# A change to a kernel

A Trainium2 kernel in Tile. Each change is traced through the code before it is run; then its result is given, and at the end why.

## The inputs

From the reference program:

~~~python
D_MODEL = 1024
BATCH = 1
SEQ = 1024
DEPTH = 2
HEAD_DIM = 64
N_FOX_HEADS = D_MODEL // (2 * HEAD_DIM)
N_RET_HEADS = D_MODEL // (2 * HEAD_DIM)
FOX_WIDTH = N_FOX_HEADS * HEAD_DIM
RET_WIDTH = N_RET_HEADS * HEAD_DIM
MIX_WIDTH = FOX_WIDTH + RET_WIDTH
D_FF = -(-8 * D_MODEL // (3 * 128)) * 128
CONV_WIDTH = 3
PLE_DIM = 256
Q_BLOCK = 128
RET_CHUNK = 128
ROPE_BASE = 10000.0
NORM_EPS = 1e-6
GN_EPS = 1e-5
IN_SIZES = (FOX_WIDTH, FOX_WIDTH, FOX_WIDTH, N_FOX_HEADS, RET_WIDTH, RET_WIDTH, RET_WIDTH, RET_WIDTH)
IN_WIDTH = sum(IN_SIZES)
SPLIT_POINTS = tuple(int(v) for v in np.cumsum(IN_SIZES)[:-1])
kernel_name = "hymba_fox_retnet_convffn_ple"
_drawn_inputs = setup_inputs
def setup_inputs(seed: int = 0) -> dict:
    key = jax.random.key(seed)
    ks = jax.random.split(key, 16)
    nrm = jax.random.normal
    f32 = jnp.float32
    return {
        'x': nrm(ks[0], (BATCH, SEQ, D_MODEL), f32),
        'p': nrm(ks[1], (DEPTH, BATCH, SEQ, PLE_DIM), f32),
        'attn_norm_w': 1.0 + 0.05 * nrm(ks[2], (DEPTH, D_MODEL), f32),
        'w_in': nrm(ks[3], (DEPTH, D_MODEL, IN_WIDTH), f32) * D_MODEL ** -0.5,
        'forget_bias': 2.0 + 0.1 * nrm(ks[4], (DEPTH, N_FOX_HEADS), f32),
        'w_out': nrm(ks[5], (DEPTH, MIX_WIDTH, D_MODEL), f32) * MIX_WIDTH ** -0.5,
        'ffn_norm_w': 1.0 + 0.05 * nrm(ks[6], (DEPTH, D_MODEL), f32),
        'w_up': nrm(ks[7], (DEPTH, D_MODEL, 2 * D_FF), f32) * D_MODEL ** -0.5,
        'conv_w': nrm(ks[8], (DEPTH, CONV_WIDTH, D_FF), f32) * CONV_WIDTH ** -0.5,
        'conv_b': 0.01 * nrm(ks[9], (DEPTH, D_FF), f32),
        'w_down': nrm(ks[10], (DEPTH, D_FF, D_MODEL), f32) * D_FF ** -0.5,
        'ple_norm_w': 1.0 + 0.05 * nrm(ks[11], (DEPTH, D_MODEL), f32),
        'w_ple_gate': nrm(ks[12], (DEPTH, D_MODEL, D_MODEL), f32) * D_MODEL ** -0.5,
        'w_ple_proj': nrm(ks[13], (DEPTH, PLE_DIM, D_MODEL), f32) * PLE_DIM ** -0.5,
        'final_norm_w': 1.0 + 0.05 * nrm(ks[14], (D_MODEL,), f32),
    }
def setup_inputs(seed=0):
    import zlib
    import numpy as np
    out = dict(_drawn_inputs(seed))
    spreads = {}
    factors = {'forget_bias': 87.504, 'conv_b': 8.0, 'ple_norm_w': 5.422}
    for name, (base, spread) in spreads.items():
        noise = np.random.default_rng([zlib.crc32(name.encode()), seed]).standard_normal(out[name].shape)
        drawn = base * np.exp(spread * noise) if base else spread * noise
        out[name] = __import__('jax').numpy.asarray(drawn.astype(out[name].dtype))
    for name, factor in factors.items():
        out[name] = (out[name] * factor).astype(out[name].dtype)
    return out
~~~

## The kernel

This version passes the check below.

~~~python
from contextlib import ExitStack
import numpy as np
import concourse.bass as bass
import concourse.tile as tile
from concourse import mybir
from concourse._compat import with_exitstack
F32 = mybir.dt.float32
F32R = mybir.dt.float32r
AF = mybir.ActivationFunctionType
ALU = mybir.AluOpType
AX = mybir.AxisListType
PSUM = bass.MemoryType.PSUM
DRAM = bass.MemoryType.DRAM
DEPTH = 2
D = 1024
T = 1024
P = 128
KC = D // P
NB = T // P
HD = 64
NH = 8
DFF = 2816
FC = DFF // P
PLE = 256
EPS = 1e-6
GN_EPS = 1e-5
BIG = 1e30
FVW = 264
PIECES = ((0,512),(512,512))
NW_ATTN, NW_FFN, NW_PLE, NW_FINAL = 0, 1, 2, 6
@with_exitstack
def trunk(ctx, tc, ap):
    nc = tc.nc
    const = ctx.enter_context(tc.tile_pool(name="const", bufs=1))
    sb = ctx.enter_context(tc.tile_pool(name="sb", bufs=1))
    ps = ctx.enter_context(tc.tile_pool(name="ps", bufs=1, space=PSUM))
    dr = ctx.enter_context(tc.tile_pool(name="dr", bufs=2, space=DRAM))
    BUFS = dict(st=6, tp=5, L=4, c=3, u=16, mh=9)
    def G(tag, name, dt=F32, shape=(P, T)):
        return sb.tile(list(shape), dt, name=name, tag=tag, bufs=BUFS[tag])
    def dpsum():
        return ps.tile([P, T], F32, name="d", tag="d", bufs=2)
    def spsum():
        return ps.tile([P, 512], F32, name="s", tag="s", bufs=4)
    def hb(name, dt=F32):
        return sb.tile([P, 512], dt, name=name, tag="hb", bufs=4)
    def small(name, shape, dt=F32, bufs=2):
        return sb.tile(list(shape), dt, name=name, tag=name, bufs=bufs)
    def cload(name, shape, src):
        t = const.tile(list(shape), F32, name=name)
        nc.sync.dma_start(t, src)
        return t
    def split(dst_hi, dst_lo, src, eng=None):
        nc.scalar.copy(dst_hi, src)
        (eng or nc.vector).tensor_tensor(dst_lo, src, dst_hi.bitcast(F32), op=ALU.subtract)
    def split_scaled(dst_hi, dst_lo, src, scale):
        nc.scalar.activation(dst_hi, src, AF.Copy, scale=scale)
        nc.vector.scalar_tensor_tensor(dst_lo, src, scale, dst_hi.bitcast(F32), op0=ALU.mult, op1=ALU.subtract)
    def load_w(src, kk, width, eng):
        raw = sb.tile([P, kk, width], F32, name="wr", tag="wr", bufs=2)
        nc.sync.dma_start(raw, src)
        hi = sb.tile([P, kk, width], F32R, name="wh", tag="wh", bufs=2)
        lo = sb.tile([P, kk, width], F32R, name="wl", tag="wl", bufs=2)
        split(hi, lo, raw, eng)
        return hi, lo
    def weight_order():
        V, G_ = nc.vector, nc.gpsimd
        for l in range(DEPTH):
            qk = lambda j: (ap["wqk"][l, j], KC, P, G_)
            tm = lambda j: [(ap["wtm"][l, j, i], 4, 256, G_) for i in range(2)]
            fv0 = [(ap["wfv"][l][i], 4, FVW, G_) for i in range(2)]
            yield from [qk(0), qk(4)] + fv0 + [qk(1), qk(5), qk(2), qk(6)] + tm(0) + [qk(3), qk(7)]
            yield from tm(1) + [qk(8), qk(12)] + tm(3) + [qk(9), qk(13), qk(10), qk(14)] + tm(2) + tm(4) + [qk(11), qk(15)]
            yield from [(ap["wproj"][l, i], 8, P, V) for i in range(2)]
            yield from [(ap["wout"][l, m], KC, P, V) for m in range(KC)]
            for kind, at in ffn_order:
                if kind == "up":
                    yield from [(ap["wup"][l, at], KC, P, V), (ap["wup"][l, FC + at], KC, P, V)]
                else:
                    rows = ap["wdown"][l, at[0] * P:(at[-1] + 1) * P, :].rearrange("(o p) n -> p o n", p=P)
                    cols = D // len(at)
                    yield from [(rows[:, :, i * cols:(i + 1) * cols], len(at), cols, V) for i in range(len(at))]
            for _ in range(len(PIECES) if l + 1 == DEPTH else 1):
                yield from [(ap["wgate"][l, m], KC, P, G_ if m % 2 else V) for m in range(KC)]
    groups = [[2 * g, 2 * g + 1] for g in range(FC // 2)]
    ffn_order = []
    for j in range(FC):
        ffn_order.append(("up", j))
        late = FC - 1 if j >= FC - 2 else j
        if late % 2 == 0 and j:
            ffn_order.append(("down", groups[j // 2 - 1]))
    ffn_order += [("down", g) for g in groups[-2:]]
    order = weight_order()
    ahead = []
    def fetch():
        for spec in order:
            ahead.append(load_w(*spec))
            return
    def weights():
        fetch()
        return ahead.pop(0)
    def mm_fm(outs, whi, wlo, xhi, xlo, start, stop):
        for x, s in ((xhi, start), (xlo, False)):
            for h in range(2):
                nc.tensor.matmul(outs[h], whi, x[:, h * 512:(h + 1) * 512], start=s, stop=False)
        for h in range(2):
            nc.tensor.matmul(outs[h], wlo, xhi[:, h * 512:(h + 1) * 512], start=False, stop=stop)
    def g_dense_fm(w, x, got, base=0, n=KC):
        d = dpsum()
        outs = [d[:, 0:512], d[:, 512:1024]]
        for k in range(n):
            mm_fm(outs, w[0][:, base + k, :], w[1][:, base + k, :], x[k][0], x[k][1], k == 0, k == n - 1)
            yield 1.3
        got.append(d)
    def dense_fm(w, x):
        got = []
        for _ in g_dense_fm(w, x, got):
            pass
        return got[0]
    def mm_tm(o, x, b, k, hi, lo, start, stop):
        tok = slice(b * P, (b + 1) * P)
        nc.tensor.matmul(o, x[k][0][:, tok], hi, start=start, stop=False)
        nc.tensor.matmul(o, x[k][0][:, tok], lo, start=False, stop=False)
        nc.tensor.matmul(o, x[k][1][:, tok], hi, start=False, stop=stop)
    def g_dense_tm(x, evac):
        ds = [dpsum(), dpsum()]
        for i in range(2):
            hi, lo = weights()
            for b in range(NB):
                o = ds[b // 4][:, (b % 4) * 256:(b % 4 + 1) * 256]
                for k in range(4):
                    mm_tm(o, x, b, 4 * i + k, hi[:, k, :], lo[:, k, :], i == 0 and k == 0 and b % 2 == 0, i == 1 and k == 3 and b % 2 == 1)
                if i == 1 and b % 2 == 1:
                    for bb in (b - 1, b):
                        evac(bb, ds[bb // 4][:, (bb % 4) * 256:(bb % 4 + 1) * 256])
                yield 1.3
    def dense_tm_wide(x, width, evac):
        w0 = weights()
        w1 = weights()
        for b in range(NB):
            if b % 2 == 0:
                d = dpsum()
            o = d[:, (b % 2) * 512:(b % 2) * 512 + width]
            for k in range(KC):
                hi, lo = (w0, w1)[k // 4]
                mm_tm(o, x, b, k, hi[:, k % 4, :], lo[:, k % 4, :], k == 0, k == KC - 1)
            evac(b, o)
    class Stats:
        def __init__(self, width=T):
            self.ssq = None
            self.n = 0
            self.width = width
        def add(self, h, room):
            if self.ssq is None:
                self.ssq = G("c", "ssq", F32, (P, self.width))
            at = 0
            for t in room:
                n = t.shape[-1]
                c = slice(at, at + n)
                at += n
                if self.n == 0:
                    nc.scalar.activation(self.ssq[:, c], h[:, c], AF.Square)
                else:
                    nc.scalar.activation(t, h[:, c], AF.Square)
                    nc.vector.tensor_tensor(self.ssq[:, c], self.ssq[:, c], t, op=ALU.add)
            self.n += 1
        def finish(self, tag="rb"):
            nb = self.width // P
            s = spsum()
            for b in range(nb):
                nc.tensor.matmul(s[:, b:b + 1], self.ssq[:, b * P:(b + 1) * P], ones[:, 0:1], start=True, stop=True)
            rc = small("rc", [P, NB])
            nc.vector.tensor_scalar(rc[:, 0:nb], s[:, 0:nb], 1.0 / D, EPS, op0=ALU.mult, op1=ALU.add)
            nc.gpsimd.tensor_tensor(rc[:, 0:nb], rc[:, 0:nb], mhalf[:, 0:nb], op=ALU.pow)
            rb = sb.tile([P, T], F32, name="rb", tag="rb", bufs=1) if tag == "rb" else hb(tag)
            for at in range(0, nb, 4):
                w = min(4, nb - at)
                s = spsum()
                for j in range(w):
                    nc.tensor.matmul(s[:, j * P:(j + 1) * P], rc[:, at + j:at + j + 1].to_broadcast([P, P]), ident, start=True, stop=True)
                nc.scalar.copy(rb[:, at * P:(at + w) * P], s[:, 0:w * P])
            return rc, rb
    def make_u(h, scale):
        hi, lo = G("u", "uh", F32R), G("u", "ul", F32R)
        split_scaled(hi, lo, h, scale)
        return hi, lo
    nw = cload("nw", [P, 7, KC], ap["nw"])
    fetch()
    x_raw = []
    for k in range(KC):
        if k == 2:
            fetch()
        t = G("mh", "x")
        nc.sync.dma_start(t, ap["xT"][k])
        x_raw.append(t)
    ident = cload("ident", [P, P], ap["ident"])
    upper = cload("upper", [P, P], ap["upper"])
    maskf = hb("maskf")
    nc.sync.dma_start(maskf[:, 0:P], ap["mask"])
    fbias = const.tile([P, DEPTH, NH], F32, name="fbias")
    nc.sync.dma_start(fbias, ap["fbias"].unsqueeze(0).to_broadcast([P, DEPTH, NH]))
    convp = cload("convp", [P, DEPTH, FC, 4], ap["conv"])
    ones = const.tile([P, P], F32, name="ones")
    nc.gpsimd.memset(ones, 1.0)
    mhalf = const.tile([P, 16], F32, name="mhalf")
    nc.gpsimd.memset(mhalf, -0.5)
    def forget_rows(flog):
        n = NB * NH
        room = hb("fr")
        e, den, z, acc, lf2, tot2, cum = (room[:, i * n:(i + 1) * n] for i in range(7))
        x = flog.rearrange("p b h -> p (b h)")
        nc.vector.tensor_scalar(e, x, -1.0, None, op0=ALU.mult)
        nc.vector.tensor_tensor(e, e, x, op=ALU.min)
        nc.scalar.activation(e, e, AF.Exp)
        nc.vector.tensor_scalar(den, e, 2.0, None, op0=ALU.add)
        nc.vector.reciprocal(den, den)
        nc.vector.tensor_tensor(e, e, den, op=ALU.mult)
        nc.vector.tensor_tensor(z, e, e, op=ALU.mult)
        terms = [2.0 / (2 * i + 1) for i in range(9)]
        nc.vector.tensor_scalar(acc, z, terms[8], terms[7], op0=ALU.mult, op1=ALU.add)
        for i in range(6, -1, -1):
            nc.vector.tensor_tensor(acc, acc, z, op=ALU.mult)
            nc.vector.tensor_scalar(acc, acc, terms[i], None, op0=ALU.add)
        nc.vector.tensor_tensor(acc, acc, e, op=ALU.mult)
        nc.vector.scalar_tensor_tensor(lf2.rearrange("p (h b) -> p h b", h=NH), flog.rearrange("p b h -> p h b"), 0.0,
                                       acc.rearrange("p (b h) -> p h b", h=NH), op0=ALU.min, op1=ALU.subtract)
        s = spsum()
        nc.tensor.matmul(s[:, 0:n], upper, lf2, start=True, stop=True)
        nc.tensor.matmul(s[:, 128:128 + n], ones, lf2, start=True, stop=True)
        tot = tot2.rearrange("p (h b) -> p h b", h=NH)
        nc.vector.memset(tot[:, :, 0:1], 0.0)
        t3 = s[:, 128:128 + n].rearrange("p (h b) -> p h b", b=NB)
        for b in range(1, NB):
            nc.vector.tensor_tensor(tot[:, :, b:b + 1], tot[:, :, b - 1:b], t3[:, :, b - 1:b], op=ALU.add)
        nc.vector.tensor_tensor(cum, s[:, 0:n], tot2, op=ALU.add)
        s2 = spsum()
        nc.tensor.transpose(s2[0:n, 0:P], cum, ident)
        rows = small("f_r", [n, P], bufs=1)
        nc.scalar.copy(rows, s2[0:n, 0:P])
        scratch = dr.tile([NH, NB * P], F32, name="cum_rows")
        nc.sync.dma_start(scratch.rearrange("h (b t) -> (h b) t", t=P), rows)
        return scratch
    def stack_pair(qd, kd, rb):
        q = G("tp", "qs")
        nc.vector.scalar_tensor_tensor(q, qd, -(HD ** -0.5), rb, op0=ALU.mult, op1=ALU.mult)
        qh, ql = G("tp", "qh", F32R), G("tp", "ql", F32R)
        split(qh, ql, q, nc.gpsimd)
        k = G("tp", "ks")
        nc.vector.tensor_tensor(k, kd, rb, op=ALU.mult)
        kh, kl = G("tp", "kh", F32R), G("tp", "kl", F32R)
        split(kh, kl, k, nc.gpsimd)
        out = []
        halves = (slice(0, HD), slice(HD, P))
        for h in range(2):
            qq, ka, kb = G("st", "qq", F32R), G("st", "ka", F32R), G("st", "kb", F32R)
            own, oth = halves[h], halves[1 - h]
            for dst, src in ((qq[own], qh[own]), (qq[oth], ql[own]), (ka[own], kh[own]), (ka[oth], kh[own]),
                             (kb[own], kl[own]), (kb[oth], kl[own])):
                nc.sync.dma_start(dst.bitcast(F32), src.bitcast(F32))
            out.append((qq, ka, kb))
        return out
    def fox_scores(L, i, qq, ka, kb, yb):
        n = (i + 1) * P
        mn = small("mn", [P, 2], bufs=6)
        qs = slice(i * P, (i + 1) * P)
        ng = (n + 511) // 512
        for g in range(ng):
            lo, hi = g * 512, min(n, (g + 1) * 512)
            s = spsum()
            w = hi - lo
            last = hi == n
            nc.tensor.matmul(s[:, 0:w], qq[:, qs], ka[:, lo:hi], start=True, stop=False)
            nc.tensor.matmul(s[:, 0:w], qq[:, qs], kb[:, lo:hi], start=False, stop=not last)
            if last:
                nc.tensor.matmul(s[:, w - P:w], identr, maskr, start=False, stop=True)
            nc.vector.tensor_tensor_reduce(
                out=L[:, lo:hi], in0=s[:, 0:w], in1=yb[:, lo:hi], scale=1.0,
                scalar=3e38 if g == 0 else mn[:, 0:1], op0=ALU.add, op1=ALU.min, accum_out=mn[:, g:g + 1])
        sm = small("fsum", [P, 1], bufs=6)
        nc.scalar.activation(L[:, 0:n], L[:, 0:n], AF.Exp, scale=-1.0, bias=mn[:, ng - 1:ng], accum_out=sm)
        nc.vector.reciprocal(sm, sm)
        if i % 2 == 0:
            nc.scalar.activation(L[:, 0:n], L[:, 0:n], AF.Copy, scale=sm)
        else:
            nc.vector.tensor_scalar(L[:, 0:n], L[:, 0:n], sm, None, op0=ALU.mult)
    class FoxStep:
        def __init__(self, h, r, ops, yb, vst, mixed):
            self.h, self.r, self.ops, self.yb, self.vst, self.mixed = h, r, ops, yb, vst, mixed
            self.room = 1 if r < 2 else 2
            self.probs = None
            self.av = None
        def scores(self, q):
            i = 2 * self.r + q
            if q == 0:
                t = [G("L", "L") for _ in range(self.room)]
                if self.room == 1:
                    n = (i + 1) * P
                    self.probs = [t[0][:, 0:n], t[0][:, n:2 * n + P]]
                else:
                    self.probs = t
            fox_scores(self.probs[q], i, *self.ops, self.yb)
            return 0.25 + (i + 1) * 0.108
        def turn(self, kp):
            s = spsum()
            w = 512 if kp < self.r else 384
            for q in range(2):
                for kk in range(2):
                    kb = 2 * kp + kk
                    p = self.probs[q][:, kb * P:(kb + 1) * P] if kb <= 2 * self.r + q else None
                    if kb == 2 * self.r + 1:
                        if q == 1:
                            nc.tensor.transpose(s[:, 256:384], p, ident)
                    else:
                        nc.tensor.transpose(s[:, kk * 256 + q * P:kk * 256 + (q + 1) * P], p, ident)
            hi, lo = hb("pth", F32R), hb("ptl", F32R)
            nc.scalar.copy(hi[:, 0:w], s[:, 0:w])
            nc.vector.tensor_tensor(lo[:, 0:w], s[:, 0:w], hi[:, 0:w].bitcast(F32), op=ALU.subtract)
            return hi, lo
        def values(self, kp, pts):
            if kp == 0:
                self.av = spsum()
            av, vst, r, h = self.av, self.vst, self.r, self.h
            for kk in range(2):
                kb = 2 * kp + kk
                for n, pt in enumerate(pts):
                    if kb == 2 * r + 1:
                        nc.tensor.matmul(av[:, P:256], vst[:, kb, :], pt[:, 256:384], start=False, stop=n == 1)
                    else:
                        nc.tensor.matmul(av[:, 0:256], vst[:, kb, :], pt[:, kk * 256:(kk + 1) * 256],
                                         start=kb == 0 and n == 0, stop=False)
            if kp == r:
                own = slice(h * HD, (h + 1) * HD)
                oth = slice((1 - h) * HD, (2 - h) * HD)
                tmp = small("avt", [P, 256], bufs=1)
                nc.scalar.copy(tmp[own], av[oth, 0:256])
                nc.vector.tensor_tensor(self.mixed[own, r * 256:(r + 1) * 256], av[own, 0:256], tmp[own], op=ALU.add)
    def g_fox_pair(ops, vst, scratch, pair, mixed):
        steps = []
        for h in range(2):
            yb = G("c", "yb")
            nc.sync.dma_start(yb, scratch[2 * pair + h:2 * pair + h + 1, :].to_broadcast([P, T]))
            steps += [FoxStep(h, r, ops[h], yb, vst[h], mixed) for r in range(4)]
        todo = [(st, q) for st in steps for q in range(2)]
        free = BUFS["L"]
        lag = None
        for n, st in enumerate(steps):
            for kp in range(st.r + 1):
                while todo:
                    nx, q = todo[0]
                    ahead_by = steps.index(nx) - n
                    if ahead_by > 2 or (q == 0 and free < nx.room) or (ahead_by > 0 and kp * 2 + 2 < q + ahead_by):
                        break
                    todo.pop(0)
                    free -= nx.room if q == 0 else 0
                    yield nx.scores(q)
                    if ahead_by > 0:
                        break
                pts = st.turn(kp)
                yield 0.46
                if lag is not None:
                    lag[0].values(*lag[1:])
                    yield 0.44
                lag = (st, kp, pts)
            free += st.room
        lag[0].values(*lag[1:])
        yield 0.44
    def rope(d, cs, sn, dec, out):
        sw = G("tp", "sw")
        for a, b in ((0, 32), (32, 0), (64, 96), (96, 64)):
            nc.scalar.copy(sw[a:a + 32, :], d[b:b + 32, :])
        nc.vector.tensor_tensor(out, d, cs, op=ALU.mult)
        nc.vector.tensor_tensor(sw, sw, sn, op=ALU.mult)
        nc.vector.tensor_tensor(out, out, sw, op=ALU.add)
        o3 = out.rearrange("p (c i) -> p c i", i=P)
        nc.vector.tensor_tensor(o3, o3, dec.unsqueeze(1).to_broadcast([P, NB, P]), op=ALU.mult)
    def g_retention(dec, qn, kn, v, rg, mixed, tail):
        kz = [G("L", "kz0"), G("L", "kz1")]
        for h in range(2):
            r0, z0 = h * HD, (1 - h) * HD
            nc.gpsimd.memset(kz[h][z0:z0 + HD, :], 0.0)
            nc.scalar.copy(kz[h][r0:r0 + HD, :], kn[r0:r0 + HD, :])
        kt = G("tp", "kt")
        for g in range(2):
            s = spsum()
            for j in range(4):
                c = 4 * g + j
                nc.tensor.transpose(s[:, j * P:(j + 1) * P], kn[:, c * P:(c + 1) * P], ident)
            nc.scalar.copy(kt[:, g * 512:(g + 1) * 512], s)
            yield 0.46
        state = [None]
        sms = []
        y = None
        lag = 2
        def chunk(c):
            cs = slice(c * P, (c + 1) * P)
            sc = spsum()
            for h in range(2):
                nc.tensor.matmul(sc[:, h * P:(h + 1) * P], kz[h][:, cs], qn[:, cs], start=True, stop=True)
            if c < NB - 1:
                nc.tensor.matmul(sc[:, 256:384], kt[:, cs], v[:, c, :], start=True, stop=True)
                new = small("state", [P, P], bufs=4)
                if state[-1] is None:
                    nc.vector.tensor_tensor(new, sc[:, 256:384], dec[:, 2, :], op=ALU.mult)
                else:
                    nc.vector.tensor_tensor(new, sc[:, 256:384], state[-1], op=ALU.add)
                    nc.vector.tensor_tensor(new, new, dec[:, 2, :], op=ALU.mult)
                state.append(new)
            sm = small("sm", [P, 2, P], bufs=3)
            nc.vector.tensor_tensor(sm, sc[:, 0:256].rearrange("p (h i) -> p h i", h=2),
                                    upper.unsqueeze(1).to_broadcast([P, 2, P]), op=ALU.mult)
            sms.append(sm)
        def inner(c):
            nonlocal y
            if c % 4 == 0:
                y = spsum()
            yc = y[:, c % 4 * P:(c % 4 + 1) * P]
            if c:
                nc.tensor.matmul(yc, qn[:, c * P:(c + 1) * P], state[c], start=True, stop=False)
            for h in range(2):
                hs = slice(h * HD, (h + 1) * HD)
                nc.tensor.matmul(yc[:, hs], sms[c][:, h, :], v[:, c, hs], start=c == 0 and h == 0, stop=h == 1)
            if c % 4 == 3:
                tail.append(group_norm(c // 4, y))
        def group_norm(g, y):
            y3 = y.rearrange("p (g e) -> p g e", e=HD)
            mean = small("gmean", [P, 8])
            nc.vector.tensor_reduce(mean, y3, axis=AX.X, op=ALU.add)
            nc.vector.tensor_scalar(mean, mean, 1.0 / HD, None, op0=ALU.mult)
            yn = hb("yn")
            yn3 = yn.rearrange("p (g e) -> p g e", e=HD)
            nc.vector.tensor_tensor(yn3, y3, mean.unsqueeze(2).to_broadcast([P, 8, HD]), op=ALU.subtract)
            sq = hb("ysq")
            nc.scalar.activation(sq, yn, AF.Square)
            var = small("gvar", [P, 8])
            nc.vector.tensor_reduce(var, sq.rearrange("p (g e) -> p g e", e=HD), axis=AX.X, op=ALU.add)
            nc.vector.tensor_scalar(var, var, 1.0 / HD, GN_EPS, op0=ALU.mult, op1=ALU.add)
            nc.gpsimd.tensor_tensor(var, var, mhalf[:, 0:8], op=ALU.pow)
            nc.vector.tensor_tensor(yn3, yn3, var.unsqueeze(2).to_broadcast([P, 8, HD]), op=ALU.mult)
            nc.vector.tensor_tensor(yn, yn, rg[:, 4 * g:4 * g + 4, :].rearrange("p c e -> p (c e)"), op=ALU.mult)
            def turn():
                s = spsum()
                for j in range(4):
                    nc.tensor.transpose(s[:, j * P:(j + 1) * P], yn[:, j * P:(j + 1) * P], ident)
                nc.scalar.copy(mixed[:, g * 512:(g + 1) * 512], s)
            return turn
        for c in range(NB + lag):
            if c < NB:
                chunk(c)
                yield 0.68
            if c in (1, 6) and tail:
                tail.pop(0)()
                yield 0.46
            if c >= lag:
                inner(c - lag)
                yield 0.66
    stats = Stats()
    u = []
    for k in range(KC):
        u.append(make_u(x_raw[k], nw[:, 2 * NW_ATTN, k:k + 1]))
    for k in range(KC):
        stats.add(x_raw[k], [x_raw[k]])
    identr = const.tile([P, P], F32R, name="identr")
    nc.scalar.copy(identr, ident)
    maskr = const.tile([P, P], F32R, name="maskr")
    nc.scalar.copy(maskr, maskf[:, 0:P])
    h = None
    h_dram = ap["xT"]
    for l in range(DEPTH):
        mixed = [None] * 8
        flog = small("flog", [P, NB, NH], bufs=1)
        def evac_v(b, s):
            for i in range(4):
                o = (i % 2) * HD
                nc.scalar.activation(vst[i][:, b, o:o + HD], s[:, i * HD:(i + 1) * HD], AF.Copy, scale=rc[:, b:b + 1])
                nc.vector.scalar_tensor_tensor(
                    vst[i][:, b, HD - o:2 * HD - o], s[:, i * HD:(i + 1) * HD], rc[:, b:b + 1],
                    vst[i][:, b, o:o + HD].bitcast(F32), op0=ALU.mult, op1=ALU.subtract)
        def evac_vf(b, s):
            evac_v(b, s)
            nc.vector.scalar_tensor_tensor(flog[:, b, :], s[:, 256:264], rc[:, b:b + 1], fbias[:, l, :],
                                           op0=ALU.mult, op1=ALU.add)
        def g_chunk(use):
            got = []
            yield from g_dense_fm(weights(), u, got)
            use(got[0])
        def g_fox_in(pair):
            got = []
            yield from g_chunk(got.append)
            yield from g_chunk(got.append)
            fox_ops[pair] = stack_pair(*got, rb)
        def g_fox_v():
            vst[0:4] = [G("mh", "vst", F32R, (P, NB, P)) for _ in range(4)]
            yield from g_dense_tm(u, evac_v)
        def g_ret_in(pair):
            if pair == 0:
                cs, sn = G("c", "cs"), G("c", "sn")
                nc.sync.dma_start(cs, ap["cos"])
                nc.sync.dma_start(sn, ap["sin"])
                nc.vector.tensor_tensor(cs, cs, rb, op=ALU.mult)
                nc.vector.tensor_tensor(sn, sn, rb, op=ALU.mult)
                ret_tab[0:2] = [cs, sn]
            dec = small("dec", [P, 3, P])
            nc.sync.dma_start(dec, ap["dec"][pair])
            ops = [dec]
            for i in range(2):
                t = G("tp", "qn" if i == 0 else "kn")
                yield from g_chunk(lambda d: rope(d, *ret_tab, dec[:, i, :], t))
                ops.append(t)
            ret_ops[pair] = ops
        def g_ret_v(tag, kind):
            dst = [G(tag, kind, F32, (P, NB, P)) for _ in range(2)]
            def evac(b, s):
                for i in range(2):
                    nc.scalar.activation(dst[i][:, b, :], s[:, i * P:(i + 1) * P], AF.Copy, scale=rc[:, b:b + 1])
            yield from g_dense_tm(u, evac)
            if kind == "rg":
                for i in range(2):
                    nc.scalar.activation(dst[i], dst[i], AF.Silu)
            ret_v[kind] = ret_v.get(kind, []) + dst
        def g_embed():
            pr = []
            for k in range(2):
                raw = sb.tile([P, 1, T], F32, name="wr", tag="wr", bufs=2)
                nc.sync.dma_start(raw[:, 0, :], ap["pT"][l, k])
                hi, lo = G("st", "ph", F32R), G("st", "pl", F32R)
                split(hi, lo, raw[:, 0, :])
                pr.append((hi, lo))
            for m in range(KC):
                if m % 4 == 0:
                    w = weights()
                got = []
                yield from g_dense_fm(w, pr, got, 2 * (m % 4), 2)
                t = G("L", "ppt")
                nc.scalar.copy(t, got[0])
                nc.sync.dma_start(pp[m], t)
        def weave(att, dense, t_att, t_dense):
            at = dt = 0.0
            while att is not None or dense is not None:
                if dense is None or (att is not None and at / t_att <= dt / t_dense):
                    step = next(att, None)
                    if step is None:
                        att = None
                    else:
                        at += step
                else:
                    step = next(dense, None)
                    if step is None:
                        dense = None
                    else:
                        dt += step
        def chain(*parts):
            for p in parts:
                yield from p
        def fox(pair):
            mixed[pair] = G("mh", "mixed")
            p2 = 2 * (pair % 2)
            return g_fox_pair(fox_ops[pair], vst[p2:p2 + 2], scratch, pair, mixed[pair])
        def ret(pair):
            mixed[4 + pair] = G("mh", "mixed")
            return g_retention(*ret_ops[pair], ret_v["rv"][pair], ret_v["rg"][pair], mixed[4 + pair], tail)
        fox_ops, ret_ops, ret_v, ret_tab, vst, tail = {}, {}, {}, [], [None] * 4, []
        pp = dr.tile([KC, P, T], F32, name="pp")
        qd = dense_fm(weights(), u)
        rc, rb = stats.finish()
        kd = dense_fm(weights(), u)
        fox_ops[0] = stack_pair(qd, kd, rb)
        vst[0:4] = [G("mh", "vst", F32R, (P, NB, P)) for _ in range(4)]
        dense_tm_wide(u, FVW, evac_vf)
        scratch = forget_rows(flog)
        TF, TR = 27.0, 12.5
        CH, TM = 10.4, 20.8
        weave(fox(0), g_fox_in(1), TF, 2 * CH)
        weave(fox(1), chain(g_fox_in(2), g_fox_v()), TF, 2 * CH + TM)
        weave(fox(2), g_fox_in(3), TF, 2 * CH)
        weave(fox(3), chain(g_ret_v("mh", "rv"), g_ret_in(0), g_ret_v("mh", "rg")), TF, 2 * CH + 2 * TM)
        weave(ret(0), g_ret_in(1), TR, 2 * CH)
        weave(ret(1), chain(g_ret_in(2), g_ret_v("st", "rv"), g_ret_v("st", "rg")), TR, 2 * CH + 2 * TM)
        weave(ret(2), g_ret_in(3), TR, 2 * CH)
        weave(ret(3), g_embed(), TR, 2 * CH)
        while tail:
            tail.pop(0)()
        room = [("L", "L"), ("tp", "tp"), ("tp", "c"), ("st", "st"), ("st", "st"), ("st", "st"), ("L", "L"), ("tp", "tp")]
        mx = []
        for c in range(8):
            mx.append((G(room[c][0], "mxh", F32R), G(room[c][1], "mxl", F32R)))
            split(*mx[c], mixed[c])
        h = []
        for m in range(KC):
            h.append(G("mh", "h"))
            nc.sync.dma_start(h[m], h_dram[m])
        stats = Stats()
        u2 = []
        for m in range(KC):
            d = dense_fm(weights(), mx)
            nc.vector.tensor_tensor(h[m], d, h[m], op=ALU.add)
            u2.append(make_u(h[m], nw[:, 2 * NW_FFN + l, m:m + 1]))
            stats.add(h[m], [d])
        u = u2
        rb = None
        def up(j):
            nonlocal rb
            ad = dense_fm(weights(), u)
            if rb is None:
                _, rb = stats.finish()
            a = G("L", "a", F32, (P, T + 2))
            nc.gpsimd.memset(a[:, 0:2], 0.0)
            nc.vector.tensor_tensor(a[:, 2:], ad, rb, op=ALU.mult)
            gd = dense_fm(weights(), u)
            c = G("L", "conv")
            cw = convp[:, l, j, :]
            nc.scalar.activation(c, a[:, 2:], AF.Identity, scale=cw[:, 2:3], bias=cw[:, 3:4])
            nc.vector.scalar_tensor_tensor(c, a[:, 1:T + 1], cw[:, 1:2], c, op0=ALU.mult, op1=ALU.add)
            nc.vector.scalar_tensor_tensor(c, a[:, 0:T], cw[:, 0:1], c, op0=ALU.mult, op1=ALU.add)
            nc.scalar.activation(c, c, AF.Gelu)
            z = G("L", "z")
            nc.vector.tensor_tensor(z, gd, rb, op=ALU.mult)
            nc.vector.tensor_tensor(z, z, c, op=ALU.mult)
            tag = "tp" if j == FC - 1 else "st"
            zh, zl = G(tag, "zh", F32R), G(tag, "zl", F32R)
            split(zh, zl, z)
            return zh, zl
        def down(zs, last):
            n = len(zs)
            for m in range(KC):
                if m % (KC // n) == 0:
                    w = weights()
                mc = slice(m % (KC // n) * P, (m % (KC // n) + 1) * P)
                outs = [spsum(), spsum()]
                for k in range(n):
                    mm_fm(outs, w[0][:, k, mc], w[1][:, k, mc], zs[k][0], zs[k][1], k == 0, k == n - 1)
                for i in range(2):
                    hs = h[m][:, i * 512:(i + 1) * 512]
                    nc.vector.tensor_tensor(hs, outs[i], hs, op=ALU.add)
                if last:
                    u2.append(make_u(h[m], nw[:, 2 * NW_PLE + l, m:m + 1]))
        z = {}
        u2 = []
        for kind, at in ffn_order:
            if kind == "up":
                z[at] = up(at)
            else:
                down([z.pop(j) for j in at], at is groups[-1])
        stats = Stats()
        for m in range(KC):
            stats.add(h[m], [G("L", "hsq")])
        u = u2
        if l + 1 < DEPTH:
            nstats = Stats()
            h_dram = dr.tile([KC, P, T], F32, name="hd")
            for m in range(KC):
                pt = G("tp", "ppt")
                nc.sync.dma_start(pt, pp[m])
                d = dense_fm(weights(), u)
                if m == 0:
                    _, rb = stats.finish()
                sg = G("L", "sg")
                nc.vector.tensor_tensor(sg, d, rb, op=ALU.mult)
                nc.scalar.activation(sg, sg, AF.Sigmoid)
                nc.vector.tensor_tensor(sg, sg, pt, op=ALU.mult)
                nc.vector.tensor_tensor(h[m], h[m], sg, op=ALU.add)
                nstats.add(h[m], [sg])
                nc.sync.dma_start(h_dram[m], h[m])
            stats = nstats
            u = [make_u(h[m], nw[:, 2 * NW_ATTN + l + 1, m:m + 1]) for m in range(KC)]
    def final_norm(pstats, t):
        _, frb = pstats.finish("frb")
        n = t.stop - t.start
        for m in range(KC):
            o = G("st", "o", F32, (P, n))
            nc.vector.scalar_tensor_tensor(o, h[m][:, t], nw[:, NW_FINAL, m:m + 1], frb[:, 0:n], op0=ALU.mult, op1=ALU.mult)
            nc.sync.dma_start(ap["out"][m][:, t], o)
    rest = None
    for at, n in PIECES:
        t = slice(at, at + n)
        pstats = Stats(n)
        for m in range(KC):
            pt = G("tp", "ppt", F32, (P, n))
            nc.sync.dma_start(pt, pp[m][:, t])
            whi, wlo = weights()
            s = (dpsum() if m % 2 else spsum())[:, 0:n]
            for k in range(KC):
                nc.tensor.matmul(s, whi[:, k, :], u[k][0][:, t], start=k == 0, stop=False)
                nc.tensor.matmul(s, whi[:, k, :], u[k][1][:, t], start=False, stop=False)
                nc.tensor.matmul(s, wlo[:, k, :], u[k][0][:, t], start=False, stop=k == KC - 1)
            if m == 3 and rest is not None:
                final_norm(*rest)
                rest = None
            if at == 0 and m == 0:
                _, rb = stats.finish()
            sg = G("L", "sg", F32, (P, n))
            nc.vector.tensor_tensor(sg, s, rb[:, t], op=ALU.mult)
            nc.scalar.activation(sg, sg, AF.Sigmoid)
            nc.vector.tensor_tensor(sg, sg, pt, op=ALU.mult)
            hp = h[m][:, t]
            nc.vector.tensor_tensor(hp, hp, sg, op=ALU.add)
            pstats.add(hp, [sg])
        rest = (pstats, t)
    final_norm(*rest)
def _tables():
    f = np.float32
    inv = f(10000.0) ** (-np.arange(0, HD, 2, dtype=f) / f(HD))
    ang = np.arange(T, dtype=f)[:, None] * inv[None, :]
    c, s = np.cos(ang).T.astype(f), np.sin(ang).T.astype(f)
    cos = np.concatenate([c] * 4, 0)
    sin = np.concatenate([-s, s, -s, s], 0)
    lg = np.log1p(-np.exp2(-5.0 - np.arange(NH)))
    i = np.arange(P)
    qd = np.exp(lg[:, None] * (i + 1.0))
    kd = np.exp(-lg[:, None] * (i + 1.0)) * HD ** -0.5
    gd = np.exp(lg * P)
    rows = lambda a: np.repeat(a.reshape(4, 2, 1, -1), HD, 2).reshape(4, P, -1)
    blk = np.kron(np.eye(2), np.ones((HD, HD)))
    g = rows(np.repeat(gd[:, None], P, 1)) * blk
    tt = np.arange(P)
    upper = (tt[None, :] >= tt[:, None])
    mask = np.where(tt[None, :] > tt[:, None], BIG, 0.0)
    out = dict(cos=cos, sin=sin, dec=np.stack([rows(qd), rows(kd), g], 2), ident=np.eye(P), upper=upper, mask=mask)
    return {k: np.ascontiguousarray(v, dtype=f) for k, v in out.items()}
def _cols(w):
    L, K, M = w.shape
    return w.reshape(L, K // P, P, M // P, P).transpose(0, 3, 2, 1, 4)
def _units(w):
    L, K, M = w.shape
    return w.reshape(L, 2, 4, P, M).transpose(0, 1, 3, 2, 4)
def kernel(**inputs):
    import concourse.bacc as bacc
    from concourse.bass_utils import run_bass_kernel_spmd
    a = {k: np.asarray(v) for k, v in inputs.items()}
    w_in = a["w_in"]
    fq, fk, fv, fl, rq, rk, rv, rg = np.split(w_in, [512, 1024, 1536, 1544, 2056, 2568, 3080], axis=2)
    cp = lambda v: v.reshape(v.shape[0], KC, P).transpose(2, 0, 1)
    nw = np.concatenate([cp(a["attn_norm_w"]), cp(a["ffn_norm_w"]), cp(a["ple_norm_w"]), cp(a["final_norm_w"][None])], 1)
    conv = np.concatenate([a["conv_w"], a["conv_b"][:, None]], 1).reshape(DEPTH, 4, FC, P).transpose(3, 0, 2, 1)
    arrays = dict(
        xT=a["x"].reshape(T, D).T.reshape(KC, P, T),
        pT=a["p"].reshape(DEPTH, T, PLE).transpose(0, 2, 1).reshape(DEPTH, 2, P, T),
        wqk=np.concatenate([_cols(w) for w in (fq, fk, rq, rk)], 1),
        wfv=_units(np.concatenate([fv[:, :, :256], fl], 2)),
        wtm=np.stack([_units(w) for w in (fv[:, :, 256:], rv[:, :, :256], rv[:, :, 256:], rg[:, :, :256], rg[:, :, 256:])], 1),
        wout=_cols(a["w_out"]),
        wup=_cols(a["w_up"]),
        wgate=_cols(a["w_ple_gate"]),
        wdown=a["w_down"],
        wproj=_cols(a["w_ple_proj"]).reshape(DEPTH, 2, 4, P, 2, P).transpose(0, 1, 3, 2, 4, 5).reshape(DEPTH, 2, P, 8, P),
        nw=nw,
        conv=conv,
        fbias=a["forget_bias"],
        **_tables(),
    )
    arrays = {k: np.ascontiguousarray(v) for k, v in arrays.items()}
    nc = bacc.Bacc("TRN2", target_bir_lowering=False, num_devices=1, dynamic_dma_scratch_size=1024)
    ap = {n: nc.dram_tensor(f"in_{n}_dram", v.shape, mybir.dt.from_np(v.dtype), kind="ExternalInput").ap() for n, v in arrays.items()}
    ap["out"] = nc.dram_tensor("out_0_dram", [KC, P, T], F32, kind="ExternalOutput").ap()
    with tile.TileContext(nc) as tc:
        trunk(tc, ap)
    r = run_bass_kernel_spmd(nc, [{f"in_{n}_dram": v for n, v in arrays.items()}], core_ids=[0])
    o = r.results[0]["out_0_dram"]
    return np.ascontiguousarray(o.reshape(D, T).T).reshape(1, T, D)
~~~

## The check

Each version is built for the chip and then run in the instruction-level simulator with its race detector on. The run must end, and the outputs must be finite and agree with the reference within bounds. A version can fail by a data race, a semaphore race, a deadlock, NaN or inf, wrong values, a read of memory that it has not written, or a refusal by the build. The simulator fills memory that was never written with NaN and refuses most reads of bytes that still belong to an earlier tile. Tile gives a tile its slot at its first write; tiles of one tag take their slots in the order in which the code first writes them, while other ready work may be reordered; a deadlock over slots is found when the kernel is built. The race detector takes semaphore waits and drains, with what follows from them, as order. Queue order serves between TensorE's matmuls and transposes, except in the row-tile case below; on another engine it does not order a compute instruction's write after an earlier compute instruction's read, whatever the distance. It also counts as data races, when nothing orders them, two engines on one PSUM bank and 32-partition quadrant, reads included; two matmuls from different row tiles of one tiling mode into one bank and quadrant; and two Pool instructions in which different Q7 cores both read or both write the same 16 partitions, the cores being counted from each operand's start partition. A wait on an engine's compute instruction covers its earlier compute instructions. Most reads of SBUF or PSUM bytes last written under another tensor's name are refused, padding included.

## Change 1, to the kernel above

~~~diff
--- before.py
+++ after.py
@@ -26,6 +26,8 @@
 GN_EPS = 1e-5
 BIG = 1e30
 FVW = 264
+DENSE = ("fi1", "fi2", "fv1", "fi3", "rv0", "ri0", "rg0", "ri1", "rv1", "ri2", "rg1", "ri3", "em0")
+SPANS = ((6, 42), (42, 83), (83, 122), (122, 160), (160, 185), (185, 215), (230, 250), (252, 270))
 PIECES = ((0,512),(512,512))
 NW_ATTN, NW_FFN, NW_PLE, NW_FINAL = 0, 1, 2, 6
 @with_exitstack
@@ -69,9 +71,12 @@
             qk = lambda j: (ap["wqk"][l, j], KC, P, G_)
             tm = lambda j: [(ap["wtm"][l, j, i], 4, 256, G_) for i in range(2)]
             fv0 = [(ap["wfv"][l][i], 4, FVW, G_) for i in range(2)]
-            yield from [qk(0), qk(4)] + fv0 + [qk(1), qk(5), qk(2), qk(6)] + tm(0) + [qk(3), qk(7)]
-            yield from tm(1) + [qk(8), qk(12)] + tm(3) + [qk(9), qk(13), qk(10), qk(14)] + tm(2) + tm(4) + [qk(11), qk(15)]
-            yield from [(ap["wproj"][l, i], 8, P, V) for i in range(2)]
+            specs = {"fi": lambda i: [qk(i), qk(4 + i)], "fv": lambda i: tm(0), "ri": lambda i: [qk(8 + i), qk(12 + i)],
+                     "rv": lambda i: tm(1 + i), "rg": lambda i: tm(3 + i),
+                     "em": lambda i: [(ap["wproj"][l, j], 8, P, V) for j in range(2)]}
+            yield from specs["fi"](0) + fv0
+            for d in DENSE:
+                yield from specs[d[:2]](int(d[2]))
             yield from [(ap["wout"][l, m], KC, P, V) for m in range(KC)]
             for kind, at in ffn_order:
                 if kind == "up":
@@ -468,7 +473,7 @@
     for l in range(DEPTH):
         mixed = [None] * 8
         flog = small("flog", [P, NB, NH], bufs=1)
-        def evac_v(b, s):
+        def evac_v(b, s, vst):
             for i in range(4):
                 o = (i % 2) * HD
                 nc.scalar.activation(vst[i][:, b, o:o + HD], s[:, i * HD:(i + 1) * HD], AF.Copy, scale=rc[:, b:b + 1])
@@ -476,7 +481,7 @@
                     vst[i][:, b, HD - o:2 * HD - o], s[:, i * HD:(i + 1) * HD], rc[:, b:b + 1],
                     vst[i][:, b, o:o + HD].bitcast(F32), op0=ALU.mult, op1=ALU.subtract)
         def evac_vf(b, s):
-            evac_v(b, s)
+            evac_v(b, s, vst)
             nc.vector.scalar_tensor_tensor(flog[:, b, :], s[:, 256:264], rc[:, b:b + 1], fbias[:, l, :],
                                            op0=ALU.mult, op1=ALU.add)
         def g_chunk(use):
@@ -489,8 +494,8 @@
             yield from g_chunk(got.append)
             fox_ops[pair] = stack_pair(*got, rb)
         def g_fox_v():
-            vst[0:4] = [G("mh", "vst", F32R, (P, NB, P)) for _ in range(4)]
-            yield from g_dense_tm(u, evac_v)
+            vst.extend(G("mh", "vst", F32R, (P, NB, P)) for _ in range(4))
+            yield from g_dense_tm(u, lambda b, s: evac_v(b, s, vst[4:]))
         def g_ret_in(pair):
             if pair == 0:
                 cs, sn = G("c", "cs"), G("c", "sn")
@@ -533,50 +538,49 @@
                 t = G("L", "ppt")
                 nc.scalar.copy(t, got[0])
                 nc.sync.dma_start(pp[m], t)
-        def weave(att, dense, t_att, t_dense):
-            at = dt = 0.0
-            while att is not None or dense is not None:
-                if dense is None or (att is not None and at / t_att <= dt / t_dense):
-                    step = next(att, None)
+        def weave(dense, units):
+            pos, n, now, done = 0.0, 0, None, 0.0
+            while dense is not None or n < len(units):
+                start, end, time, make = units[n] if n < len(units) else (1e9, 2e9, 1.0, None)
+                if dense is None or (pos >= start and done / time <= (pos - start) / (end - start)):
+                    if now is None:
+                        now = make()
+                    step = next(now, None)
                     if step is None:
-                        att = None
+                        now, done = None, 0.0
+                        n += 1
                     else:
-                        at += step
+                        done += step
                 else:
                     step = next(dense, None)
                     if step is None:
                         dense = None
                     else:
-                        dt += step
+                        pos += step
         def chain(*parts):
             for p in parts:
                 yield from p
         def fox(pair):
             mixed[pair] = G("mh", "mixed")
-            p2 = 2 * (pair % 2)
-            return g_fox_pair(fox_ops[pair], vst[p2:p2 + 2], scratch, pair, mixed[pair])
+            return g_fox_pair(fox_ops[pair], vst[2 * pair:2 * pair + 2], scratch, pair, mixed[pair])
         def ret(pair):
             mixed[4 + pair] = G("mh", "mixed")
             return g_retention(*ret_ops[pair], ret_v["rv"][pair], ret_v["rg"][pair], mixed[4 + pair], tail)
-        fox_ops, ret_ops, ret_v, ret_tab, vst, tail = {}, {}, {}, [], [None] * 4, []
+        fox_ops, ret_ops, ret_v, ret_tab, vst, tail = {}, {}, {}, [], [], []
         pp = dr.tile([KC, P, T], F32, name="pp")
         qd = dense_fm(weights(), u)
         rc, rb = stats.finish()
         kd = dense_fm(weights(), u)
         fox_ops[0] = stack_pair(qd, kd, rb)
-        vst[0:4] = [G("mh", "vst", F32R, (P, NB, P)) for _ in range(4)]
+        vst.extend(G("mh", "vst", F32R, (P, NB, P)) for _ in range(4))
         dense_tm_wide(u, FVW, evac_vf)
         scratch = forget_rows(flog)
-        TF, TR = 27.0, 12.5
-        CH, TM = 10.4, 20.8
-        weave(fox(0), g_fox_in(1), TF, 2 * CH)
-        weave(fox(1), chain(g_fox_in(2), g_fox_v()), TF, 2 * CH + TM)
-        weave(fox(2), g_fox_in(3), TF, 2 * CH)
-        weave(fox(3), chain(g_ret_v("mh", "rv"), g_ret_in(0), g_ret_v("mh", "rg")), TF, 2 * CH + 2 * TM)
-        weave(ret(0), g_ret_in(1), TR, 2 * CH)
-        weave(ret(1), chain(g_ret_in(2), g_ret_v("st", "rv"), g_ret_v("st", "rg")), TR, 2 * CH + 2 * TM)
-        weave(ret(2), g_ret_in(3), TR, 2 * CH)
-        weave(ret(3), g_embed(), TR, 2 * CH)
+        makers = {"fi": lambda i: g_fox_in(i), "fv": lambda i: g_fox_v(), "ri": lambda i: g_ret_in(i),
+                  "rv": lambda i: g_ret_v(("mh", "st")[i], "rv"), "rg": lambda i: g_ret_v(("mh", "st")[i], "rg"),
+                  "em": lambda i: g_embed()}
+        units = [(a, e, 27.0, lambda i=i: fox(i)) for i, (a, e) in enumerate(SPANS[:4])]
+        units += [(a, e, 12.5, lambda i=i: ret(i)) for i, (a, e) in enumerate(SPANS[4:])]
+        weave(chain(*(makers[d[:2]](int(d[2])) for d in DENSE)), units)
         while tail:
             tail.pop(0)()
         room = [("L", "L"), ("tp", "tp"), ("tp", "c"), ("st", "st"), ("st", "st"), ("st", "st"), ("L", "L"), ("tp", "tp")]
~~~

### Trace

1. Hunks in order.
 - Constants `DENSE` (13 dense units) and `SPANS` (8 spans).
 - `weight_order`: weight specs now come from a table walked in `DENSE` order; tags `wr/wh/wl`.
 - `evac_v` takes `vst` as an argument; `evac_vf` passes it.
 - `g_fox_v` extends `vst` to 8 tiles (tag `mh`) and evacuates into `vst[4:]`.
 - `weave` takes one dense chain and a list of attention units.
 - `fox` slices `vst[2*pair:2*pair+2]`; `vst` starts as `[]`.
 - Eight `weave` calls become one. No pool size, shape or matmul flag changes; what moves is the order of first writes, among others in `mh`(9), `tp`(5), `c`(3) and PSUM `d`(2).

2. Do weights match their users? `yield from specs["fi"](0) + fv0` gives qk(0), qk(4), fv0 x2, then each `DENSE` name. `chain(*(makers[d[:2]](int(d[2])) for d in DENSE))` consumes in the same order: two `weights()` calls per fi and ri, two per fv, rv, rg, and two in `g_embed` (m = 0, 4). "fv1" maps to `tm(0)`; rv0, rv1 to tm(1), tm(2); rg0, rg1 to tm(3), tm(4), matching the `wtm` stack. The lambdas read `l` while the generator is suspended at that same `l`. The star only creates generators; their bodies run lazily.

3. Positions at 1.3 per step, 16 steps per unit (20.8): fi1 ends 20.8, fi2 41.6, fv1 62.4, fi3 83.2, rv0 104, ri0 124.8, rg0 145.6, ri1 166.4, rv1 187.2, ri2 208, rg1 228.8, ri3 249.6, em0 270.4. A fox pair sums to 11.78 + 9.2 + 8.8 = 29.8 against `27.0`, so it overruns its span by about a tenth: fox0 ends near 45.5, fox1 near 87, fox2 near 125.5, fox3 near 163.5. A ret sums to about 12.1 to 12.6 and ends close to its span's end.

4. Can a unit start before its operands exist in Python? A unit's closing code runs on the next `next`, one step past its end. The tight cases are ret2 and ret3. `ret_v["rg"]` for pairs 2 and 3 is set on the step after 228.8, which leaves `pos` = 230.1, and only then is `pos >= 230` true. `ret_ops[3]` is set on the step after 249.6, leaving 250.9; start 252 is met at 252.2. fox1 needs `fox_ops[1]` (set after 20.8), fox2 needs `vst[4:6]` (allocated from 41.6, written by 62.4), fox3 needs fi3, ret0 needs rg0 (145.6 < 160), ret1 needs ri1 (166.4 < 185). No missing key. The loop ends too: with `n == len(units)` the sentinel start 1e9 leaves dense running until it is `None`.

5. Does `vst` name the right tiles? `evac_vf` runs while the list has four entries; `evac_v` uses indices 0..3. Later `vst[4:]` holds heads 4..7. fox(0..3) take 0:2, 2:4, 4:6, 6:8. Each tile's two 64-column halves are written for every b before the fox that reads them begins.

6. Does `mh` overflow? First writes in code order: vst0-3, mixed0, mixed1 (about 47), vst4-7 (i = 1, b = 1, position 53.3). By then fox0 has been wholly emitted, so vst0,1 are free: vst2,3, mixed0,1, vst4-7 make 8. Then mixed2 and the rv pair at 94.9: fox1 is over, giving mixed0-2, vst4-7, rv x2 = 9. Next mixed3 (about 127), then rg at 136.5: mixed0-3, vst6, vst7, rv x2, rg x2 = 10 against 9. At that position fox3 has done 27·14.5/38 = 10.3, while head 0 needs nearly 15, so vst6 still has readers later in the code.

7. Is that tenth tile a deadlock? The second rg tile's write waits for vst6, read last by head 0's `values(3, ...)`. That work needs `s`, `hb`, `L`, `mn`, `fsum`, `avt`, yb0, pair 3's `st` tiles and mixed3, whose slot precedes rg in `mh`. None is produced by rg0 or by a later dense unit, and none of those tags has a dense tile waiting in front of it. Meanwhile rg holds both `d` slots, which fox never takes. Other ready work may be reordered past the blocked write, so head 0 finishes, vst6 is released and rg continues: a stall, with no cycle.

8. `c` has 3 slots. Order: fox2 yb0, yb1, then `cs`, `sn` (104), then fox3 yb0, yb1. `sn` waits for fox2's yb0, whose scores need nothing from ri0. `cs`, `sn` now live until ri3, so fox3 has one slot. yb0 takes it after fox2's yb1; the yb1 load waits for yb0. Is head 0 behind yb1 anywhere? `todo` lists all head 0 scores before head 1's, so yb0's last read precedes every instruction that reads yb1, also in the `s` and `L` orders. It resolves.

9. `st` and `tp` in the early units. fi1's `stack_pair` falls at 20.8 with fox0 at about 11: its copies wait for fox0's scores and pin qh, ql, kh, kl (4 of 5 `tp`). fi2's `q` takes the fifth; `qh` waits for fox0. Then pair 2's four wait for fox1's scores, and fi3's for the same; pair 3's wait for fox2's. While fi3 is blocked, `kd` holds a `d` slot and rv0 stalls. Each wait points to a fox unit whose inputs lie earlier: fox1 needs pair 1, fox2 needs pair 2 and fv1 (before fi3), fox3 needs pair 3. ri0's `sw` can take the fifth slot while `qn` waits for pair 3's copies, so for fox2. Acyclic.

10. `tp` in the ret phase: qn0, kn0, qn1, then ret0's kt (about 164), then sw and kn1 (past 166.4) make 6. kn0's last readers are the `kz` copies and the `kt` transposes, both independent of ri1, so kn0 frees the slot. For ri2 beside ret1: qn1, kt, qn2, sw, kn2 = 5. For ri3 beside ret2, likewise 5.

11. The rest. `dec`: ri2's load at 187.2 follows ret0's emission. `mh` later: mixed0-3, rv x2, rg x2, mixed4 = 9; mixed5 follows ret0's release. `st` at em0: rv, rg for pairs 2 and 3 plus ph, pl x2 = 8; the second ph/pl wait for ret2's last step or two, which use no `st`, `wr` or `d` slot. `L` with ret3: two kz plus rotating ppt. The leftover `tail` closure is popped at c == 1 of the next ret, and the last after the weave. In `hb` it pins one yn, leaving three.

12. Races and values: no new instruction form, operand partition, PSUM bank sharing or accumulation flag appears; only issue order moves, and Tile tracks the dependencies. `tail` closures write their own `mixed`, captured per ret.

13. Weighing: no fault found on any schedule traced. The riskiest access is rg's second `mh` tile, tenth for nine slots, closed by `lag[0].values(*lag[1:])` of fox3's head 0, which can run without it; next is fox3's yb1 in `c`, closed by the order of `todo`. The remaining risk is a slot deadlock at build. The forecast is a pass.

Verdict before the run: it passes the check (chance of passing: 83 in 100).

### Result

The version passed the check.

## Why change 1 passed

A near version read memory that it had not written, or went out of bounds:

~~~text
RuntimeError: Attempt to read data for sbuf tensor vst_1394 (id: 208) accessed memory that's potentially conflicting with
  - x_94 (line 42, id: 20)
~~~

From that version to this one:

~~~diff
--- before.py
+++ after.py
@@ -474,5 +474,5 @@
         mixed = [None] * 8
         flog = small("flog", [P, NB, NH], bufs=1)
-        def evac_v(b, s):
+        def evac_v(b, s, vst):
             for i in range(4):
                 o = (i % 2) * HD
@@ -482,5 +482,5 @@
                     vst[i][:, b, o:o + HD].bitcast(F32), op0=ALU.mult, op1=ALU.subtract)
         def evac_vf(b, s):
-            evac_v(b, s)
+            evac_v(b, s, vst)
             nc.vector.scalar_tensor_tensor(flog[:, b, :], s[:, 256:264], rc[:, b:b + 1], fbias[:, l, :],
                                            op0=ALU.mult, op1=ALU.add)
@@ -495,6 +495,6 @@
             fox_ops[pair] = stack_pair(*got, rb)
         def g_fox_v():
-            vst[0:4] = [G("mh", "vst", F32R, (P, NB, P)) for _ in range(4)]
-            yield from g_dense_tm(u, evac_v)
+            vst.extend(G("mh", "vst", F32R, (P, NB, P)) for _ in range(4))
+            yield from g_dense_tm(u, lambda b, s: evac_v(b, s, vst[4:]))
         def g_ret_in(pair):
             if pair == 0:
@@ -563,10 +563,9 @@
         def fox(pair):
             mixed[pair] = G("mh", "mixed")
-            p2 = 2 * (pair % 2)
-            return g_fox_pair(fox_ops[pair], vst[p2:p2 + 2], scratch, pair, mixed[pair])
+            return g_fox_pair(fox_ops[pair], vst[2 * pair:2 * pair + 2], scratch, pair, mixed[pair])
         def ret(pair):
             mixed[4 + pair] = G("mh", "mixed")
             return g_retention(*ret_ops[pair], ret_v["rv"][pair], ret_v["rg"][pair], mixed[4 + pair], tail)
-        fox_ops, ret_ops, ret_v, ret_tab, vst, tail = {}, {}, {}, [], [None] * 4, []
+        fox_ops, ret_ops, ret_v, ret_tab, vst, tail = {}, {}, {}, [], [], []
         pp = dr.tile([KC, P, T], F32, name="pp")
         qd = dense_fm(weights(), u)
@@ -574,5 +573,5 @@
         kd = dense_fm(weights(), u)
         fox_ops[0] = stack_pair(qd, kd, rb)
-        vst[0:4] = [G("mh", "vst", F32R, (P, NB, P)) for _ in range(4)]
+        vst.extend(G("mh", "vst", F32R, (P, NB, P)) for _ in range(4))
         dense_tm_wide(u, FVW, evac_vf)
         scratch = forget_rows(flog)
~~~

The place most easily broken is which V tiles pair 1 receives. `weave` now calls `make()` lazily. fox1 starts at `pos` 42 or later and only after fox0, near 45.5. `g_fox_v` runs its first line earlier, on the step that leaves 41.6 (two units of 20.8). The near version's `vst[0:4] = [...]` rebinds all four entries there, so `vst[p2:p2 + 2]` for pair 1 gives two fresh tiles meant for pair 3. Their first write is `evac_v` at i = 1, b = 1, position 53.3, while fox1's first `values` call comes soon after 45.5.

That fits the refusal: `vst_1394` is read on bytes that still belong to `x_94`, an earlier tile of the same tag `mh`. The message does not name the pair; pair 1 is the likely one.

In this version `vst.extend(...)` keeps entries 0 to 3, `vst[2 * pair:2 * pair + 2]` gives pair 1 the tiles 2:4 written by `dense_tm_wide`, and `vst[4:]` sends the new evacuation to tiles 4 to 7. The kernel before the change reused entries safely because `weave(fox(1), chain(...))` evaluated the slice before the chain ran. The deciding rule is the refusal of reads of another tile's bytes, from the check and the message; the early read follows from the code.

The trace in hindsight. The forecast was right. Step 5 decided it, with step 4: entries 0 to 3 stay, fox1 takes 2:4, and `vst[4:6]` is written by 62.4, before fox2 at 83. It states the naming correctly but not the danger of the lazy `make()`, and step 13 ranks the tenth `mh` tile higher. Recounted: 20.8 per unit, 29.78 per fox pair, ten `mh` tiles against nine, six `tp` tiles and eight `st` tiles all hold. The pass settles the doubts of steps 7, 8, 9, 10 and 11 about a slot deadlock for this order in the build; it says nothing about a run on a chip.

To carry over. When a schedule change makes consumers be created lazily, check each list they slice at creation: an entry rebound by a producer that now runs earlier hands them tiles not yet written.
